# A change to a kernel

A Trainium2 kernel in raw Bass. Each change is traced through the code before it is run; then its result is given, and at the end why.

## The inputs

From the reference program:

~~~python
D_MODEL = 1024
BATCH = 1
SEQ = 256
DEPTH = 1
CHUNK = 64
CONV_A_GROUPS = 8
CONV_A_GROUP_DIM = D_MODEL // 16
CONV_A_DIM = CONV_A_GROUPS * CONV_A_GROUP_DIM
CONV_A_WIDTH = 3
DN_HEADS = 4
DN_HEAD_DIM = D_MODEL // 8
DN_DIM = DN_HEADS * DN_HEAD_DIM
DN_CONV_WIDTH = 4
MIX_DIM = CONV_A_DIM + DN_DIM
IN_PROJ_DIM = 3 * CONV_A_DIM + 4 * DN_DIM + 2 * DN_HEADS
N_GROUPS = 4
EXPERTS_PER_GROUP = 8
N_EXPERTS = N_GROUPS * EXPERTS_PER_GROUP
TOP_K = 2
EXPERT_FF = D_MODEL // 2
MOE_BLOCK = 128
EPS = 1e-6
DEPTH_2 = 2
N_EVEN = (DEPTH_2 + 1) // 2
N_ODD = DEPTH_2 // 2
RET_HEADS = 4
RET_DV = D_MODEL // 2 // RET_HEADS
RET_DK = RET_DV
ROPE_BASE = 10000.0
GLA_HEADS = 4
GLA_DV = D_MODEL // 2 // GLA_HEADS
GLA_DK = GLA_DV // 2
GLA_RANK = 16
GLA_TAU = 16.0
AB_IN = sum(AB_SIZES)
HGRN_DK = 128
HGRN_HEADS = D_MODEL // HGRN_DK
HGRN_DV = D_MODEL // HGRN_HEADS
C_IN = 4 * D_MODEL
D_FF = ((8 * D_MODEL // 3 + 255) // 256) * 256
N_EXPERTS_2 = 8
_drawn_inputs = setup_inputs
def setup_inputs(seed=0):
    out = dict(first_inputs(seed))
    for name, value in second_inputs(seed + 1).items():
        if name != "x":
            out[name + "_2"] = value
    return out
def setup_inputs(seed=0):
    import zlib
    import numpy as np
    out = dict(_drawn_inputs(seed))
    spreads = {}
    factors = {'norm_mix_g_2': 2.91,
     'norm_ffn_g_2': 9.13,
     'final_norm_g_2': 8.076,
     'gla_b_a2_2': 4.074,
     'ret_norm_g_2': 22.853,
     'gla_norm_g_2': 8.0,
     'hgrn_lb_logits_2': 8.0,
     'hgrn_norm_g_2': 30.417}
    for name, (base, spread) in spreads.items():
        noise = np.random.default_rng([zlib.crc32(name.encode()), seed]).standard_normal(out[name].shape)
        drawn = base * np.exp(spread * noise) if base else spread * noise
        out[name] = __import__('jax').numpy.asarray(drawn.astype(out[name].dtype))
    for name, factor in factors.items():
        out[name] = (out[name] * factor).astype(out[name].dtype)
    return out
~~~

## The kernel

This version passes the check below. Parts that the changes do not touch are left out, as marked.

~~~python
from contextlib import ExitStack
import concourse.bass as bass
from concourse import mybir
import numpy as np
F32 = mybir.dt.float32
F32R = mybir.dt.float32r
I32 = mybir.dt.int32
ALU = mybir.AluOpType
ACT = mybir.ActivationFunctionType
AX_X = mybir.AxisListType.X
EXP_LN = "natural_log_exp_and_others"
P = 128
T = 256
NT = T // P
D = 1024
KC = D // P
CH = 64
NCH = T // CH
H4 = 4
HC = H4 * T
PIECE = 4096
SLOTS = 7
DENSE_SLOTS = 5
TOKENS, HIS = 5, 6
LEVELS = (32, 16, 8, 4, 2, 1)
# ... lines 26 to 32 left out
C_HALF = C_RETK + H4
# ... lines 34 to 36 left out
CONSTS = C_SMALL_END
# ... lines 38 to 46 left out
SMALLS = _at
# ... lines 48 to 60 left out
        both = p // (2 * s) == f // (2 * s)
# ... lines 62 to 72 left out
class Steps:
    def __init__(self, sem, label, known, found):
        self.sem, self.label, self.known, self.found, self.n = sem, label, known, found, 0
    def step(self):
        self.n += 1
        return self.sem, 1
    def name(self, what):
        assert (self.label, what) not in self.found, (self.label, what)
        self.found[self.label, what] = self.n
    def at(self, what):
        return self.sem, self.known[self.label, what] if self.known else 1
    def last(self, back=0):
        return self.sem, self.n - back
def program(nc, known, A, upto=99):
    found = {}
    ctx = ExitStack()
    with ctx:
        def sb(name, shape, dt=F32):
            return ctx.enter_context(nc.sbuf_tensor(name, shape, dt))
        def sem(name):
            return ctx.enter_context(nc.semaphore(name))
        def steps(label):
            return Steps(sem(label), label, known, found)
# ... lines 96 to 103 left out
        consts = sb("consts", [P, CONSTS])
        small = sb("small", [P, SMALLS])
# ... lines 106 to 111 left out
        psum = ctx.enter_context(nc.psum_tensor("psum", [P, 8, 512], F32))
# ... lines 113 to 115 left out
        before = consts[:, C_BEFORE:C_BEFORE + P]
        def level_mask(n):
            return consts[:, C_LEVEL + n * P:C_LEVEL + (n + 1) * P]
        def param(name, n=1, at=0):
            return small[:, SMALL[name] + at:SMALL[name] + at + n]
# ... lines 121 to 123 left out
        def carve_r(at, n):
            part = 0
# ... lines 126 to 129 left out
            return arena_r[part][:, at:at + n]
        def bank(b, n=1):
            return psum[:, b:b + n, :].rearrange("p b c -> p (b c)")
        def per_head(ap):
            return ap.rearrange("p (h t) -> p h t", h=H4)
        def inst(ap, h, t):
            return ap[:, h * T + t * P:h * T + t * P + P]
        def spread(mask, n=8):
            return mask.unsqueeze(1).to_broadcast([P, n, P])
# ... lines 139 to 144 stand in the diff
        loaded_positions = sem("loaded_positions")
        out_written = sem("out_written")
        stages = ("mix1", "route1", "mix2", "ffn", "hgrn", "route2", "final")
        V = {s: steps(f"{s}_vector") for s in stages}
        S = {s: steps(f"{s}_scalar") for s in stages}
# ... lines 150 to 152 left out
        for m in ("moe1", "moe2"):
            moe_sems[m] = {w: sem(f"{m}_{w}") for w in (
# ... lines 155 to 157 left out
        gathered_lo, hiddenT_lo = sem("moe2_gathered_lo"), sem("moe2_hiddenT_lo")
        weights_hi, weights_lo = sem("moe2_weights_hi"), sem("moe2_weights_lo")
# ... lines 160 to 180 left out
        for half in range(2):
# ... lines 182 to 211 left out
        a_pos = carve(tail_at + HC * 8, T).bitcast(I32)
        block = ctx.enter_context(nc.Block())
# ... lines 214 to 225 stand in the diff
                    elif wait_before is not None:
                        wait_before(slot)
                    if name.startswith("ffn_gu"):
                        for half, (src, k, w) in enumerate(view):
                            sp.dma_start(ring[:, slot, :].rearrange("p (k a n) -> p k a n", a=2, n=256)[:, :, half, :],
                                         src).then_inc(landed[part][slot], 16)
                    else:
                        send(view, slot, landed[part][slot])
            send_part("one", ONE)
            if upto == 1:
                sp.wait_ge(*V["mix1"].at("x_out1"))
                sp.dma_start(A["out"], xT[:, :, :]).then_inc(out_written, 16)
                sp.wait_ge(out_written, 16)
# ... lines 239 to 243 left out
            for s in range(6):
                if s < DENSE_SLOTS:
                    last = max(n for n in range(n_one) if n % DENSE_SLOTS == s)
                    sp.wait_ge(*piece_used(ONE[last][0]))
                else:
                    sp.wait_ge(*piece_used("z"))
                w, k, n = ((wg1, KC, FF1), (wu1, KC, FF1), (wd1, 4, D))[s // 2]
                send((w[s % 2].rearrange("(k p) n -> p k n", p=P), k, n), s, landed["moe1"][s])
            sp.wait_ge(*V["route1"].at("trips"))
            trips1 = sp.value_load(trips[0:1, 0:1], min_val=PAIRS, max_val=PAIRS * PASSES1)
            pair_reg = sp.alloc_register("pair")
            with sp.Fori(1, trips1) as i:
# ... lines 256 to 258 left out
                for s in range(6):
                    sp.wait_ge(moe_sems["moe1"][("gate_done", "up_done", "down_done")[s // 2]], i + 1)
                    send(moe1_piece(expert[s % 2], s), s, landed["moe1"][s])
            def after_moe1(slot):
                if slot < 6:
                    sp.wait_ge(moe_sems["moe1"][("gate_done", "up_done", "down_done")[slot // 2]], trips1 + 1)
            if upto == 2:
                sp.wait_ge(moe_sems["moe1"]["spread_added"], trips1 * 4 + 5)
                sp.dma_start(A["out"], xT[:, :, :]).then_inc(out_written, 16)
                sp.wait_ge(out_written, 16)
                return
            sp.wait_ge(moe_sems["moe1"]["spread_added"], trips1 * 4 + 5)
            sp.dma_start(a_pos, A["positions"]).then_inc(loaded_positions, 16)
            for up_, mark in ((3, ("mix2", "x_out2")), (4, ("ffn", "x")), (5, ("hgrn", "x_out3"))):
                if upto == up_:
# ... lines 274 to 276 left out
                    sp.wait_ge(*V[mark[0]].at(mark[1]))
                    sp.dma_start(A["out"], xT[:, :, :]).then_inc(out_written, 16)
                    sp.wait_ge(out_written, 16)
# ... lines 280 to 318 left out
        def norm_scalar(act, st, tag, waits):
# ... lines 320 to 322 left out
            for half in range(2):
                sq = SQ[:, half * 1024:(half + 1) * 1024]
                nc.scalar.activation(sq.rearrange("p (k t) -> p k t", t=T), xT[:, half * 4:half * 4 + 4, :],
                                     ACT.Square).then_inc(*s.step())
                s.name(f"{tag}_sq{half}")
            act.wait_ge(*E[st].at(f"{tag}_sum"))
            nc.scalar.activation(RSTD, bank(7)[:, 0:T], ACT.Ln, bias=eps_col, scale=1.0 / D).then_inc(*s.step())
            act.wait_ge(*s.last())
            nc.scalar.activation(RSTD, RSTD, ACT.Exp, scale=-0.5).then_inc(*s.step())
            s.name(f"{tag}_rstd")
        def norm_tensor(pe, st, tag, waits=()):
            for w in waits:
# ... lines 335 to 342 left out
        def norm_vector(v, st, tag, gain, out, name, waits=()):
            v.wait_ge(*S[st].at(f"{tag}_rstd"))
            for w in waits:
# ... lines 346 to 353 left out
        proj_count = [0]
# ... lines 355 to 361 left out
        def tokens_hi(act, st, tag="h"):
            for half in range(2):
                act.wait_ge(*V[st].at(tag if half else f"{tag}_first"))
                ks = slice(4 * half, 4 * half + 4)
                nc.scalar.activation(tok[0][:, ks, :], hT[:, ks, :], ACT.Copy).then_inc(*S[st].step())
                S[st].name(f"tok_hi{half}")
        def round_next(act, st, part, names, name, half):
            after = names[names.index(name) + 1]
# ... lines 370 to 378 left out
        def weights_hi_of(act, st, part, name, quarters, before=None):
            n = order[part].index(name)
            _, landed_sem, value = piece(part, name)
            w = ring[:, n % DENSE_SLOTS, :].rearrange("p (k n) -> p k n", n=512)
            act.wait_ge(landed_sem, value)
            for q in quarters:
                if before is not None:
                    act.wait_ge(*E[st].at(f"{before}_q{q}"))
# ... lines 387 to 408 stand in the diff
                        pe.wait_ge(*wait)
                pe.wait_ge(*G[st].at(f"{name}_lo{q}"))
                c = slice(q * P, (q + 1) * P)
                for k in range(KC):
                    mm = three(bank(b0 + half)[:, j * T:(j + 1) * T], (w_hi[:, k, c], lo[:, k, c]),
                               (tok[0][:, k, :], tok[1][:, k, :]), k == 0, k == KC - 1)
                mm.then_inc(*E[st].step())
                E[st].name(f"{name}_q{q}")
# ... lines 417 to 428 stand in the diff
                    if half == 0:
                        for wait in free(t):
                            pe.wait_ge(*wait)
                    ts = slice(t * P, (t + 1) * P)
                    for k in range(KC):
                        mm = three(bank(b0 + t)[:, c], (tok[0][:, k, ts], tok[1][:, k, ts]),
                                   (w_hi[:, k, c], lo[:, k, c]), k == 0, k == KC - 1)
                    mm.then_inc(*E[st].step())
                    if half == 1:
                        E[st].name(f"{name}_{t}")
# ... lines 439 to 444 stand in the diff
                self.src = src.rearrange("p (k t) -> p k t", t=T)
                self.waits = waits
            def block(self, b, chunks, first):
                wt, _, _ = piece(self.part, f"{self.tag}_{b // 4}")
                w = wt.rearrange("p (k n) -> p k n", n=512)
                for k in chunks:
                    mm = nc.tensor.matmul(bank(b // 2)[:, (b % 2) * T:(b % 2 + 1) * T],
                                          w[:, k, (b % 4) * P:(b % 4 + 1) * P], self.src[:, k, :],
                                          start=(first and k == chunks[0] and b % 2 == 0),
                                          stop=(not first and k == chunks[-1]), skip_group_check=True)
                return mm
            def fill(self, n):
                for _ in range(n):
                    if self.done == 8:
                        return
                    if self.done == 0:
                        for w in self.waits:
                            self.pe.wait_ge(*w)
                    if self.done % 4 == 0:
                        _, landed_sem, value = piece(self.part, f"{self.tag}_{self.done // 4}")
                        self.pe.wait_ge(landed_sem, value)
                    self.block(self.done, self.early, True)
                    self.done += 1
# ... lines 468 to 479 left out
        PROJ3 = [f"h{w}{half}" for half in range(2) for w in "fqig"] + ["out3_0", "out3_1"]
        def free_by(st, names, name, marks):
            n = names.index(name)
            return (lambda half: []) if n < 2 else (lambda half: marks(names[n - 2], half))
# ... lines 484 to 487 left out
        base = 3120 + 3 * HC + 3072
# ... lines 489 to 493 left out
        m1_sq = m1_mt
        base += 2 * HC
        m1_AT = carve(base, HC)
        m1_vb, m1_kbg, m1_kd = (carve(base + HC * (1 + n), HC) for n in range(3))
        base += 4 * HC
        m1_S = [carve(base, 512), carve(base + 512, 512)]
        base += 1024
        m1_g = carve(base, 128)
        base += 128
        m1_expG, m1_kb, m1_DT = (carve(HC * n, HC) for n in range(3))
        m1_LT = m1_kb
# ... lines 505 to 511 stand in the diff
        def ht(ap):
            return ap.rearrange("p (h t) -> p h t", t=NT)
# ... lines 514 to 523 stand in the diff
                    mm = nc.tensor.matmul(bank(6)[:, t * 8:t * 8 + 8], hT[:, k, t * P:(t + 1) * P], tail[:, k, :],
# ... lines 525 to 527 left out
            def proj(name):
# ... lines 529 to 534 stand in the diff
                nc.tensor.matmul(bank(6)[:, 16:24], causal, gcol["g"], start=True, stop=True)
# ... lines 536 to 538 left out
            for h in range(H4):
# ... lines 540 to 609 left out
            for n in range(1, len(LEVELS)):
# ... lines 611 to 625 left out
                for half in range(2):
                    pe.wait_ge(*s.at(f"U{n}_{half}"))
# ... lines 628 to 680 left out
            out.fill(2)
            pe.wait_ge(*s.at("o_sq"))
            for half in range(2):
                mm = nc.tensor.matmul(bank(4 + half), ones[:, :], m1_sq[1][:, half * 512:(half + 1) * 512],
# ... lines 685 to 687 left out
            out.finish(v.at("y"))
# ... lines 689 to 698 stand in the diff
            tokens_hi(act, st)
            act.wait_ge(*v.at("logits"))
            nc.scalar.activation(gcol["t0"], gcol["beta"], ACT.Exp, scale=-1.0).then_inc(*s.step())
            nc.scalar.activation(gcol["t2"], gcol["t1"], ACT.Exp).then_inc(*s.step())
            act.wait_ge(*s.last())
            nc.scalar.activation(gcol["t2"], gcol["t2"], ACT.Ln, bias=1.0).then_inc(*s.step())
            nc.scalar.activation(m1_g[:, 96:100], param("a_log", 4), ACT.Exp).then_inc(*s.step())
            s.name("gates")
            def keep(name, out, func=ACT.Copy):
                b0 = 2 * (PROJ1.index(name) % 2)
                for half in range(2):
                    round_next(act, st, "one", PROJ1, name, half)
                    act.wait_ge(*e.at(f"{name}_{half}"))
                    nc.scalar.activation(out(half), bank(b0 + half).rearrange("p (b t) -> p b t", t=T),
                                         func).then_inc(*s.step())
                    s.name(f"{name}_{half}")
            def two(ap, half):
# ... lines 716 to 722 left out
            nc.scalar.activation(m1_sq[0], m1_ycat[:, 0:HC], ACT.Square).then_inc(*s.step())
# ... lines 724 to 728 left out
            nc.scalar.activation(m1_expG, bank(4, 2), ACT.Exp).then_inc(*s.step())
            s.name("expG")
            act.wait_ge(*v.at("gdiff"))
            nc.scalar.activation(m1_g[:, 64:80], m1_g[:, 64:80], ACT.Exp).then_inc(*s.step())
            s.name("gexp")
            act.wait_ge(*v.at("DT_raw"))
            nc.scalar.activation(m1_DT, m1_DT, ACT.Exp).then_inc(*s.step())
            s.name("DT")
            act.wait_ge(*e.at("ya_sum"))
            nc.scalar.activation(m1_ac, bank(4, 2), ACT.Ln, bias=eps_col, scale=1.0 / CH).then_inc(*s.step())
            s.name("ya_ln")
            act.wait_ge(*s.last())
            nc.scalar.activation(m1_ac, m1_ac, ACT.Exp, scale=-0.5).then_inc(*s.step())
            s.name("ya_rstd")
            keep("z", lambda half: two(m1_sz, half), ACT.Silu)
            for n, w in enumerate("qkv"):
                nc.scalar.activation(m1_conv[:, n * HC:(n + 1) * HC], m1_conv[:, n * HC:(n + 1) * HC],
                                     ACT.Silu).then_inc(*s.step())
                s.name(f"silu_{w}")
            for n, w in enumerate("qk"):
# ... lines 749 to 751 left out
                nc.scalar.activation(m1_sq[n], m1_conv[:, n * HC:(n + 1) * HC], ACT.Square).then_inc(*s.step())
# ... lines 753 to 755 left out
            for n, (w, out, b) in enumerate((("q", m1_X, 4), ("k", m1_Y, 0))):
                act.wait_ge(*e.at(f"{w}_sum"))
                nc.scalar.activation(out, bank(b, 2), ACT.Ln, bias=eps_col).then_inc(*s.step())
                act.wait_ge(*s.last())
                nc.scalar.activation(out, out, ACT.Exp, scale=-0.5).then_inc(*s.step())
                s.name(f"{w}_rstd")
            act.wait_ge(*e.at("X0"))
            nc.scalar.activation(m1_X, bank(4, 2), ACT.Copy).then_inc(*s.step())
            s.name("X0")
            for n in range(1, len(LEVELS)):
                for half in range(2):
                    act.wait_ge(*e.at(f"U{n}_{half}"))
                    if n > 1:
                        act.wait_ge(*e.at(f"Z{n - 1}_{half}"))
                    nc.scalar.activation(m1_U[:, half * 512:(half + 1) * 512], bank(4 + half), ACT.Copy)\
                        .then_inc(*s.step())
                    s.name(f"U{n}_{half}")
            act.wait_ge(*e.at("wT"))
# ... lines 774 to 783 stand in the diff
            act.wait_ge(*s.last())
            nc.scalar.activation(m1_X, m1_X, ACT.Exp, scale=-0.5).then_inc(*s.step())
            s.name("o_rstd")
# ... lines 787 to 792 stand in the diff
                if n == 1:
# ... lines 794 to 801 left out
        def mixer1_vector(dve):
            st = "mix1"
            e, s, v = E[st], S[st], V[st]
# ... lines 805 to 814 stand in the diff
            dve.wait_ge(*e.at("tail"))
            lg = bank(6)[:, 0:16].rearrange("p (t n) -> p n t", n=8)
            nc.vector.tensor_copy(ht(gcol["beta"]), lg[:, 0:4, :]).then_inc(*v.step())
            nc.vector.tensor_tensor(ht(gcol["t3"]), lg[:, 4:8, :],
                                    param("dt_bias", 4).unsqueeze(2).to_broadcast([P, H4, NT]), ALU.add)\
# ... lines 820 to 829 left out
            nc.vector.reciprocal(gcol["beta"], gcol["t0"]).then_inc(*v.step())
# ... lines 831 to 854 left out
            for n, w in enumerate("qkv"):
                for half in range(2):
                    dve.wait_ge(*s.at(f"{w}_{half}"))
# ... lines 858 to 937 left out
            for n in range(1, len(LEVELS)):
                last = n == len(LEVELS) - 1
                for half in range(2):
                    dve.wait_ge(*e.at(f"Z{n}_{half}"))
# ... lines 942 to 951 left out
            for c in range(NCH):
# ... lines 953 to 959 left out
                if c < NCH - 1:
# ... lines 961 to 963 left out
                    for h in range(H4):
# ... lines 965 to 971 left out
                    v.name(f"S{c}")
# ... lines 973 to 979 stand in the diff
            add_residual(dve, st, "out1")
        def add_residual(dve, st, tag):
            for b in range(4):
                dve.wait_ge(*E[st].at(f"{tag}_{b // 2}_{b % 2}"))
# ... lines 984 to 998 left out
        HALF = PIECE // 2
        class Moe:
            def __init__(self, name, st, part, per, slots, experts, units, groups, gain, router, cell):
                self.name, self.st, self.part, self.per, self.slots = name, st, part, per, slots
                self.experts, self.units, self.groups, self.gain, self.router = experts, units, groups, gain, router
                self.n_router = experts + groups
                self.iters, self.passes = experts // per, T // slots
                self.width = experts * self.passes + 2 * per
                self.cell = trips[0:1, cell:cell + 1]
                self.sem = moe_sems[name]
                self.slot = r_slot[:, 0:NT * self.width].rearrange("p (t c) -> p t c", t=NT)
                self.gate = r_gate[:, 0:NT * self.width].rearrange("p (t c) -> p t c", t=NT)
# ... lines 1011 to 1071 left out
            def do(ins):
                ins.then_inc(*v.step())
                dve.wait_ge(*v.last())
# ... lines 1075 to 1360 left out
        def moe2_tensor(pe):
# ... lines 1362 to 1373 left out
            def gate_or_up(i, what, u):
                m_ = MOE2_ORDER.index((what, u))
                out = bank(m.banks(u)["gu".index(what)])
                for half in range(2):
# ... lines 1378 to 1380 left out
                    lo = ring_r[m_ % SLOTS][:, half * HALF:(half + 1) * HALF].rearrange("p (k n) -> p k n", n=512)
# ... lines 1382 to 1409 left out
            def down(i, u):
# ... lines 1411 to 1414 left out
                for half in range(2):
# ... lines 1416 to 1418 left out
                    lo = ring_r[m_ % SLOTS][:, half * HALF:(half + 1) * HALF].rearrange("p (f n) -> p f n", n=D)
# ... lines 1420 to 1592 left out
        c_w = [carve(0, HC), carve(HC, HC)]
        c_qt, c_kt, c_AT = (carve(HC * n, HC) for n in (2, 3, 4))
# ... lines 1595 to 1601 left out
        NL = len(LEVELS)
        class Gated:
            def __init__(self, st, tag, nb, q, k, g, v, gate, y, gain):
                self.st, self.tag, self.nb = st, tag, nb
                self.q, self.k, self.g, self.v, self.gate, self.y, self.gain = q, k, g, v, gate, y, gain
                self.N = nb * T
                self.w = [w[:, 0:self.N] for w in c_w]
                self.kt = c_kt[:, 0:self.N]
                self.padded = nb == 2
# ... lines 1611 to 1619 left out
        def gated_tensor_round(pe, x, n):
            v, tag = V[x.st], x.tag
            b0 = 4 + 2 * (n % 2)
            if n == 0:
                pe.wait_ge(*v.at(tag + "ready"))
                scores(pe, x, "r0", x.k, c_qt if x.padded else x.q, b0)
            else:
                pe.wait_ge(*v.at(f"{tag}q{n}"))
                pe.wait_ge(*G[x.st].at(f"{tag}k{n}"))
                if n >= 2:
                    pe.wait_ge(*v.at(f"{tag}taken{n - 2}"))
                scores(pe, x, f"r{n}", x.kt, c_qt, b0)
        def gated_scalar_round(act, x, n):
            s, v = S[x.st], V[x.st]
            w = x.w[n % 2]
            act.wait_ge(*v.at(f"{x.tag}d{n}"))
            nc.scalar.activation(w, w, ACT.Abs).then_inc(*s.step())
            act.wait_ge(*s.last())
            nc.scalar.activation(w, w, ACT.Exp, scale=-1.0).then_inc(*s.step())
            s.name(f"{x.tag}w{n}")
        def gated_pool_round(pool, x, n):
            pool.wait_ge(*S[x.st].at(f"{x.tag}w{n}"))
            if n >= 2:
                pool.wait_ge(*E[x.st].at(f"{x.tag}r{n - 1}"))
            nc.gpsimd.tensor_tensor(x.kt, x.k, x.w[n % 2], ALU.mult).then_inc(*G[x.st].step())
            G[x.st].name(f"{x.tag}k{n}")
# ... lines 1646 to 1655 left out
        def scaled_queries(dve, x, w, scale=1.0):
# ... lines 1657 to 1665 left out
        def gated_vector_round(dve, x, n):
            e, s, v = E[x.st], S[x.st], V[x.st]
            tag = x.tag
            if n < NL:
                if n >= 1:
                    dve.wait_ge(*v.last())
                gated_difference(dve, x, n + 1)
            if n >= 1:
                dve.wait_ge(*s.at(f"{tag}w{n}"))
                if n >= 2 or x.padded:
                    dve.wait_ge(*e.at(f"{tag}r{n - 1}"))
                scaled_queries(dve, x, x.w[n % 2])
                v.name(f"{tag}q{n}")
                take_scores(dve, x, n - 1)
# ... lines 1680 to 1705 left out
        def gated_scalar_end(act, x):
            s, v = S[x.st], V[x.st]
            tag = x.tag
            act.wait_ge(*v.at(tag + "last"))
            nc.scalar.activation(x.w[1], x.g, ACT.Exp).then_inc(*s.step())
            s.name(tag + "eg")
            nc.scalar.activation(x.w[0], x.w[0], ACT.Abs).then_inc(*s.step())
            act.wait_ge(*s.last())
            nc.scalar.activation(x.w[0], x.w[0], ACT.Exp, scale=-1.0).then_inc(*s.step())
            s.name(tag + "el")
            for b in range(x.N // 512):
                act.wait_ge(*E[x.st].at(f"{tag}kr{b}"))
                for half in range(2):
                    nc.scalar.activation(c_kd[half][:, b * 512:(b + 1) * 512], bank(4 + b), ACT.Copy,
                                         scale=consts[:, C_HALF + half:C_HALF + half + 1]).then_inc(*s.step())
            s.name(tag + "kd")
        def gated_pool_end(pool, x):
            pool.wait_ge(*S[x.st].at(x.tag + "el"))
            nc.gpsimd.tensor_tensor(x.kt, x.k, x.w[0], ALU.mult).then_inc(*G[x.st].step())
            G[x.st].name(x.tag + "kl")
        def gated_tensor_end(pe, x, out=None):
            e, v = E[x.st], V[x.st]
            pe.wait_ge(*G[x.st].at(x.tag + "kl"))
            pe.wait_ge(*v.at(f"{x.tag}taken{NL}"))
            k_rows(pe, x, x.kt)
            attend_tensor(pe, x, out)
# ... lines 1732 to 1739 left out
        def attend_tensor(pe, x, out=None):
# ... lines 1741 to 1757 left out
            for c in range(NCH):
# ... lines 1759 to 1765 left out
                for h in range(H4):
# ... lines 1767 to 1770 left out
                    mm = nc.tensor.matmul(o, value(h, t), inst(c_AT, h, t)[:, off:off + CH],
# ... lines 1772 to 1774 left out
            if out:
                out.fill(2)
            pe.wait_ge(*s.at(tag + "osq"))
            for half in range(2):
                mm = nc.tensor.matmul(bank(4 + half), ones[:, :], c_w[0][:, half * 512:(half + 1) * 512],
# ... lines 1780 to 1786 stand in the diff
                if c > 1:
                    dve.wait_ge(*e.at(f"{tag}o{c - 1}"))
                for h in range(H4):
# ... lines 1790 to 1792 left out
                    else:
                        nc.vector.scalar_tensor_tensor(c_S[c % 2][:, hs], c_S[(c - 1) % 2][:, hs], decay(h, c),
                                                       bank(4 + c % 2)[:, hs], ALU.mult, ALU.add)\
# ... lines 1796 to 1803 stand in the diff
            v.name(tag + "y")
            dve.wait_ge(*v.last())
# ... lines 1806 to 1826 stand in the diff
                s.name(f"{name}_{half}")
        def halves(ap):
            return lambda half: ap[:, half * 512:(half + 1) * 512]
# ... lines 1830 to 1837 left out
        def mixer2_tensor(pe):
# ... lines 1839 to 1848 left out
            def proj(name, rows_=False):
                (project_rows if rows_ else project)(
                    pe, st, "two", name, free_by(st, PROJ2, name, lambda n, half: [s.at(f"{n}_{half}")]))
# ... lines 1852 to 1893 left out
        def mixer2_scalar(act, waits):
# ... lines 1895 to 1906 left out
            def keep(name, out, **kw):
                keep_banks(act, st, name, PROJ2, B2, out, **kw)
# ... lines 1909 to 1941 left out
            for b in range(2):
                act.wait_ge(*e.at(f"akr{b}"))
                for half in range(2):
                    for h in (2 * b, 2 * b + 1):
                        nc.scalar.activation(c_kd[half][:, h * T:(h + 1) * T],
                                             bank(4 + b)[:, (h % 2) * T:(h % 2 + 1) * T], ACT.Copy,
                                             scale=c_retk[:, half * 4 + h:half * 4 + h + 1]).then_inc(*s.step())
# ... lines 1949 to 1966 left out
            def do(ins):
                ins.then_inc(*v.step())
                dve.wait_ge(*v.last())
# ... lines 1970 to 2048 left out
        def ffn_unit(n):
# ... lines 2050 to 2052 left out
            _, landed_sem, value = piece("two", name)
# ... lines 2054 to 2063 left out
        def ffn_tensor(pe):
# ... lines 2065 to 2068 left out
            def gate_or_up(n, a, c):
                _, lo, hi, _, name = ffn_unit(n)
# ... lines 2071 to 2077 left out
            def down(n, c):
                _, lo, hi, _, name = ffn_unit(n)
# ... lines 2080 to 2103 left out
        def ffn_scalar(act):
            st = "ffn"
            e, s, v = E[st], S[st], V[st]
            def split(n):
                src, _, hi, landed_at, _ = ffn_unit(n)
# ... lines 2109 to 2113 left out
            def hidden_hi(c):
# ... lines 2115 to 2117 left out
                nc.scalar.activation(f_hid_hi[c % 2], f_hid[c % 2], ACT.Copy).then_inc(*s.step())
                s.name(f"hid_hi{c}")
            def after(what, c):
                if what == "g":
# ... lines 2122 to 2124 left out
                    nc.scalar.activation(f_silu[c % 2], bank(2 * (c % 2)), ACT.Silu).then_inc(*s.step())
# ... lines 2126 to 2136 left out
        def ffn_weights_lo(dve, n):
            src, lo, hi, _, _ = ffn_unit(n)
            dve.wait_ge(*S["ffn"].at(f"w_hi{n}"))
            nc.vector.tensor_tensor(lo, src, hi.bitcast(F32), ALU.subtract).then_inc(*V["ffn"].step())
            V["ffn"].name(f"w_lo{n}")
        def ffn_vector(dve):
# ... lines 2143 to 2153 left out
            def after(what, c):
# ... lines 2155 to 2174 left out
        HG = []
        for half in range(2):
            g_, k_, q_, v_, gate_ = (carve(tail_at + HC * (5 * half + n), HC) for n in range(5))
            HG.append(Gated("hgrn", f"h{half}", 4, q_, k_, g_, v_, gate_, y_cat[:, half * HC:(half + 1) * HC],
                            param("hgrn_g")))
        def hgrn_tensor(pe):
            st = "hgrn"
# ... lines 2182 to 2198 stand in the diff
                if n >= 2:
                    out.fill(1)
            gated_tensor_end(pe, HG[1], out)
            out.finish(v.at("h1y"))
        def hgrn_scalar(act):
            st = "hgrn"
            e, s, v = E[st], S[st], V[st]
            act.preload_act_table_set(EXP_LN)
            weights_hi_of(act, st, "two", "hf0", range(4))
            norm_scalar(act, st, "n", [V["ffn"].at("x")])
            tokens_hi(act, st)
            act.wait_ge(*v.at("lbdiff"))
            nc.scalar.activation(c_small[:, 40:56], c_small[:, 40:56], ACT.Exp).then_inc(*s.step())
# ... lines 2212 to 2263 stand in the diff
            def do(ins):
                ins.then_inc(*v.step())
                dve.wait_ge(*v.last())
            lb = param("lb", 16)
# ... lines 2268 to 2274 left out
            norm_vector(dve, st, "n", param("mix2_g", 8, 8), hT, "h")
# ... lines 2276 to 2278 left out
            do(nc.vector.reciprocal(m, m))
            do(nc.vector.tensor_tensor(l0, l0, m, ALU.mult))
            do(nc.vector.tensor_tensor(l1, l1, m, ALU.mult))
            do(nc.vector.tensor_tensor(l1, l1, l0, ALU.add))
# ... lines 2283 to 2294 stand in the diff
                    nc.vector.scalar_tensor_tensor(x.k[:, hs], x.k[:, hs], c_omlb[:, n:n + 1], x.g[:, hs],
                                                   ALU.mult, ALU.mult).then_inc(*v.step())
                dve.wait_ge(*v.last())
                for h in range(H4):
                    hs = slice(h * T, (h + 1) * T)
                    n = half * H4 + h
                    nc.vector.tensor_scalar(x.g[:, hs], x.g[:, hs], c_omlb[:, n:n + 1], c_lb[:, n:n + 1],
                                            ALU.mult, ALU.add).then_inc(*v.step())
                v.name(f"h{half}f")
            def second(half):
                x = HG[half]
# ... lines 2306 to 2325 stand in the diff
            attend_vector(dve, HG[1], decay)
            add_residual(dve, st, "out3")
        def final_tensor(pe):
            norm_tensor(pe, "final", "n")
        def final_scalar(act, waits):
            act.preload_act_table_set(EXP_LN)
            norm_scalar(act, "final", "n", waits)
        def final_vector(dve):
            norm_vector(dve, "final", "n", param("final2_g", 8), hT, "h")
        @block.tensor
        def _(pe):
# ... lines 2337 to 2356 left out
        def _(act):
# ... lines 2358 to 2377 left out
        def _(pool):
# ... lines 2379 to 2386 left out
        def _(dve):
# ... lines 2388 to 2409 left out
def laid_out(inputs):
# ... lines 2411 to 2420 left out
    parts = {
# ... lines 2422 to 2438 left out
def write_out(nc, known, arrays, upto=99):
    A = {n: nc.dram_tensor(f"in_{n}", a.shape, mybir.dt.from_np(a.dtype), kind="ExternalInput").ap()
         for n, a in arrays.items()}
    A["out"] = nc.dram_tensor("out_0", (P, KC, T), F32, kind="ExternalOutput").ap()
# ... lines 2443 to 2447 left out
    core = {"target_bir_lowering": False, "num_devices": 1, "dynamic_dma_scratch_size": 1024}
# ... lines 2449 to 2454 left out
~~~

## The check

Each version is built for the chip and then run in the instruction-level simulator with its race detector on. The run must end, and the outputs must be finite and agree with the reference within bounds. A version can fail by a data race, a semaphore race, a deadlock, NaN or inf, wrong values, a read of memory that it has not written, or a refusal by the build. The simulator fills memory that was never written with NaN and refuses most reads of bytes that still belong to an earlier tile. The race detector takes semaphore waits and drains, with what follows from them, as order. Queue order serves between TensorE's matmuls and transposes, except in the row-tile case below; on another engine it does not order a compute instruction's write after an earlier compute instruction's read, whatever the distance. It also counts as data races, when nothing orders them, two engines on one PSUM bank and 32-partition quadrant, reads included; two matmuls from different row tiles of one tiling mode into one bank and quadrant; and two Pool instructions in which different Q7 cores both read or both write the same 16 partitions, the cores being counted from each operand's start partition. A wait on an engine's compute instruction covers its earlier compute instructions. Most reads of SBUF or PSUM bytes last written under another tensor's name are refused, padding included.

## Change 1, to the kernel above

~~~diff
--- before.py
+++ after.py
@@ -139,6 +139,7 @@
         def blocks(ap):
             return ap.rearrange("p (n i) -> p n i", i=P)
         loaded_small = sem("loaded_small")
+        loaded_consts = sem("loaded_consts")
         loaded_x = sem("loaded_x")
         landed = {part: [sem(f"{part}_landed_{s}") for s in range(SLOTS)]
                   for part in ("one", "moe1", "two", "moe2")}
@@ -214,12 +215,15 @@
         @block.sync
         def _(sp):
             sp.dma_start(xT[:, :, :], A["xT"]).then_inc(loaded_x, 16)
+            sp.dma_start(small[:, :], A["small"]).then_inc(loaded_small, 16)
             def send(view, slot, landed_sem):
                 src, k, n = view
                 sp.dma_start(ring[:, slot, 0:k * n].rearrange("p (k n) -> p k n", n=n), src)\
                     .then_inc(landed_sem, 16)
             def send_part(part, pieces, wait_before=None):
                 for n, (name, view) in enumerate(pieces):
+                    if part == "one" and n == 1:
+                        sp.dma_start(consts[:, :], A["consts"]).then_inc(loaded_consts, 16)
                     slot = n % DENSE_SLOTS
                     if n >= DENSE_SLOTS:
                         sp.wait_ge(*piece_used(pieces[n - DENSE_SLOTS][0]))
@@ -387,22 +391,22 @@
                 c = slice(q * P, (q + 1) * P)
                 nc.scalar.activation(w_hi[:, :, c], w[:, :, c], ACT.Copy).then_inc(*S[st].step())
                 S[st].name(f"{name}_hi{q}")
-        def weights_lo_of(pool, st, part, name):
+        def weights_lo_of(pool, st, part, name, quarters=range(4)):
             n = order[part].index(name)
             w = ring[:, n % DENSE_SLOTS, :].rearrange("p (k n) -> p k n", n=512)
             lo = ring_r[n % DENSE_SLOTS][:, :].rearrange("p (k n) -> p k n", n=512)
-            for q in range(4):
+            for q in quarters:
                 pool.wait_ge(*S[st].at(f"{name}_hi{q}"))
                 c = slice(q * P, (q + 1) * P)
                 nc.gpsimd.tensor_tensor(lo[:, :, c], w[:, :, c], w_hi[:, :, c].bitcast(F32), ALU.subtract)\
                     .then_inc(*G[st].step())
                 G[st].name(f"{name}_lo{q}")
-        def project(pe, st, part, name, free):
+        def project(pe, st, part, name, free, quarters=range(4)):
             lo = ring_r[slot_of(part, name)][:, :].rearrange("p (k n) -> p k n", n=512)
             b0 = 2 * (proj_count[0] % 2)
-            proj_count[0] += 1
+            proj_count[0] += 3 in quarters
             pe.wait_ge(*V[st].at("tok_lo"))
-            for q in range(4):
+            for q in quarters:
                 half, j = q // 2, q % 2
                 if j == 0:
                     for wait in free(half):
@@ -417,12 +421,12 @@
                 if j == 1:
                     E[st].name(f"{name}_{half}")
             return b0
-        def project_rows(pe, st, part, name, free):
+        def project_rows(pe, st, part, name, free, quarters=range(4)):
             lo = ring_r[slot_of(part, name)][:, :].rearrange("p (k n) -> p k n", n=512)
             b0 = 2 * (proj_count[0] % 2)
-            proj_count[0] += 1
+            proj_count[0] += 3 in quarters
             pe.wait_ge(*V[st].at("tok_lo"))
-            for half in range(2):
+            for half in sorted({q // 2 for q in quarters}):
                 pe.wait_ge(*G[st].at(f"{name}_lo{2 * half + 1}"))
                 c = slice(half * 256, (half + 1) * 256)
                 for t in range(NT):
@@ -439,6 +443,14 @@
                 for q in (2 * half, 2 * half + 1):
                     E[st].name(f"{name}_q{q}")
             return b0
+        class ProjectionFill:
+            def __init__(self, proj, name):
+                self.proj, self.name, self.done = proj, name, 0
+            def fill(self, n):
+                for _ in range(n):
+                    if self.done < 4:
+                        self.proj(self.name, (self.done,))
+                        self.done += 1
         class OutProjection:
             def __init__(self, pe, st, part, tag, src, early, waits):
                 self.pe, self.st, self.part, self.tag, self.early, self.done = pe, st, part, tag, early, 0
@@ -505,7 +517,6 @@
         m1_X, m1_Y, m1_U = (carve(3120 + 3 * HC + 3072 + HC * n, HC) for n in range(3))
         m1_kd2 = m1_expG
         m1_u, m1_wT = m1_mt
-        m1_o = m1_U
         m1_q, m1_k, m1_v = (m1_conv[:, n * HC:(n + 1) * HC] for n in range(3))
         gcol = {n: m1_g[:, 8 * i:8 * i + 8] for i, n in enumerate(
             ("beta", "g", "gc", "gl", "t0", "t1", "t2", "t3", "egc", "kdec0", "kdec1", "bg"))}
@@ -514,10 +525,10 @@
         def mixer1_tensor(pe):
             st = "mix1"
             e, s, v = E[st], S[st], V[st]
-            pe.wait_ge(loaded_small, 32)
             pe.wait_ge(*v.at("ready"))
             norm_tensor(pe, st, "n")
             pe.wait_ge(*v.at("h"))
+            pe.wait_ge(loaded_small, 16)
             tail = param("tail1", 64).rearrange("p (k n) -> p k n", n=8)
             for t in range(NT):
                 for k in range(KC):
@@ -529,6 +540,7 @@
                 project(pe, st, "one", name, free_by(st, PROJ1, name, lambda n, half: [s.at(f"{n}_{half}")]))
             for name in ("a_h", "a_c", "a_b", "q"):
                 proj(name)
+            pe.wait_ge(loaded_consts, 16)
             pe.wait_ge(*v.at("g"))
             gv = ht(gcol["g"])
             for h in range(1):
@@ -689,10 +701,9 @@
         def mixer1_scalar(act):
             st = "mix1"
             e, s, v = E[st], S[st], V[st]
-            act.dma_start(small[:, :], A["small"]).then_inc(loaded_small, 16)
-            act.dma_start(consts[:, :], A["consts"]).then_inc(loaded_small, 16)
             act.preload_act_table_set(EXP_LN)
             act.wait_ge(loaded_x, 16)
+            act.wait_ge(loaded_small, 16)
             act.wait_ge(*v.at("ready"))
             norm_scalar(act, st, "n", [])
             weights_hi_of(act, st, "one", "a_h", range(4))
@@ -774,10 +785,7 @@
             nc.scalar.activation(m1_wT, bank(0, 2), ACT.Copy).then_inc(*s.step())
             s.name("wT")
             act.wait_ge(*e.at(f"o{NCH - 1}"))
-            nc.scalar.activation(m1_o, bank(6, 2), ACT.Copy).then_inc(*s.step())
-            s.name("o")
-            act.wait_ge(*s.last())
-            nc.scalar.activation(m1_sq[1], m1_o, ACT.Square).then_inc(*s.step())
+            nc.scalar.activation(m1_sq[1], bank(6, 2), ACT.Square).then_inc(*s.step())
             s.name("o_sq")
             act.wait_ge(*e.at("o_sum"))
             nc.scalar.activation(m1_X, bank(4, 2), ACT.Ln, bias=eps_col, scale=1.0 / P).then_inc(*s.step())
@@ -787,6 +795,7 @@
         def mixer1_pool(pool):
             st = "mix1"
             g, v = G[st], V[st]
+            pool.wait_ge(loaded_consts, 16)
             for name in PROJ1[:-2]:
                 weights_lo_of(pool, st, "one", name)
             for n in range(1, len(LEVELS)):
@@ -805,10 +814,11 @@
             nc.vector.memset(ones[:, :], 1.0).then_inc(*v.step())
             nc.vector.memset(eps_col, EPS).then_inc(*v.step())
             v.name("ready")
-            dve.wait_ge(loaded_small, 32)
+            dve.wait_ge(loaded_small, 16)
             norm_vector(dve, st, "n", param("mix_g", 8), hT, "h")
             tokens_lo(dve, st)
             dve.wait_ge(*v.last())
+            dve.wait_ge(loaded_consts, 16)
             nc.vector.memset(m1_convin[:, :, 0:3], 0.0).then_inc(*v.step())
             nc.vector.memset(m1_ahx[:, :, 0:2], 0.0).then_inc(*v.step())
             v.name("pads")
@@ -973,7 +983,7 @@
                     dve.wait_ge(*v.last())
             dve.wait_ge(*s.at("o_rstd"))
             yb = m1_ycat[:, HC:2 * HC]
-            nc.vector.scalar_tensor_tensor(yb, m1_o, param("dn_g"), m1_X, ALU.mult, ALU.mult).then_inc(*v.step())
+            nc.vector.scalar_tensor_tensor(yb, bank(6, 2), param("dn_g"), m1_X, ALU.mult, ALU.mult).then_inc(*v.step())
             dve.wait_ge(*v.last())
             nc.vector.tensor_tensor(yb, yb, m1_sz, ALU.mult).then_inc(*v.step())
             v.name("y")
@@ -1780,7 +1790,7 @@
                                       start=True, stop=True)
             mm.then_inc(*e.step())
             e.name(tag + "osum")
-        def attend_vector(dve, x, decay):
+        def attend_vector(dve, x, decay, meanwhile=None):
             e, s, v, tag = E[x.st], S[x.st], V[x.st], x.tag
             for c in range(NCH - 1):
                 dve.wait_ge(*e.at(f"{tag}Sp{c}"))
@@ -1796,8 +1806,10 @@
                             .then_inc(*v.step())
                 v.name(f"{tag}S{c}")
                 dve.wait_ge(*v.last())
+            if meanwhile:
+                meanwhile()
             dve.wait_ge(*s.at(tag + "orstd"))
-            nc.vector.scalar_tensor_tensor(x.y, c_AT, x.gain, c_w[1], ALU.mult, ALU.mult).then_inc(*v.step())
+            nc.vector.scalar_tensor_tensor(x.y, bank(6, 2), x.gain, c_w[1], ALU.mult, ALU.mult).then_inc(*v.step())
             dve.wait_ge(*v.last())
             dve.wait_ge(*s.at(tag + "gate"))
             nc.vector.tensor_tensor(x.y, x.y, x.gate, ALU.mult).then_inc(*v.step())
@@ -1806,21 +1818,17 @@
         def attend_scalar(act, x):
             e, s, tag = E[x.st], S[x.st], x.tag
             act.wait_ge(*e.at(f"{tag}o{NCH - 1}"))
-            nc.scalar.activation(c_AT, bank(6, 2), ACT.Copy).then_inc(*s.step())
-            act.wait_ge(*s.last())
-            nc.scalar.activation(c_w[0], c_AT, ACT.Square).then_inc(*s.step())
+            nc.scalar.activation(c_w[0], bank(6, 2), ACT.Square).then_inc(*s.step())
             s.name(tag + "osq")
             act.wait_ge(*e.at(tag + "osum"))
             nc.scalar.activation(c_w[1], bank(4, 2), ACT.Ln, bias=eps_col, scale=1.0 / P).then_inc(*s.step())
             act.wait_ge(*s.last())
             nc.scalar.activation(c_w[1], c_w[1], ACT.Exp, scale=-0.5).then_inc(*s.step())
             s.name(tag + "orstd")
-        def keep_banks(act, st, name, names, base, out, func=ACT.Copy, scale=1.0, blocks_=True, waits=()):
+        def keep_banks(act, st, name, names, base, out, func=ACT.Copy, scale=1.0, parts=range(2)):
             e, s = E[st], S[st]
             b0 = 2 * ((base + names.index(name)) % 2)
-            for w in waits:
-                act.wait_ge(*w)
-            for half in range(2):
+            for half in parts:
                 round_next(act, st, "two", names, name, half)
                 act.wait_ge(*e.at(f"{name}_{half}"))
                 nc.scalar.activation(out(half), bank(b0 + half), func, scale=scale).then_inc(*s.step())
@@ -2182,17 +2190,20 @@
             e, s, v = E[st], S[st], V[st]
             norm_tensor(pe, st, "n")
             pe.wait_ge(*v.at("h"))
-            def proj(name):
+            def proj(name, quarters=range(4)):
                 (project_rows if name[1] == "i" else project)(
-                    pe, st, "two", name, free_by(st, PROJ3, name, lambda n, half: [s.at(f"{n}_{half}")]))
-            for what in "fqig":
+                    pe, st, "two", name, free_by(st, PROJ3, name, lambda n, half: [s.at(f"{n}_{half}")]), quarters)
+            for what in "fqi":
                 proj(f"h{what}0")
-            for n, what in enumerate("fqig"):
-                gated_tensor_round(pe, HG[0], 2 * n)
-                proj(f"h{what}1")
-                if 2 * n + 1 <= NL:
-                    gated_tensor_round(pe, HG[0], 2 * n + 1)
-            gated_tensor_end(pe, HG[0])
+            gated_tensor_round(pe, HG[0], 0)
+            n = 1
+            for name in ("hg0", "hf1", "hq1"):
+                for half in range(2):
+                    proj(name, (2 * half, 2 * half + 1))
+                    gated_tensor_round(pe, HG[0], n)
+                    n += 1
+            proj("hi1")
+            gated_tensor_end(pe, HG[0], ProjectionFill(proj, "hg1"))
             out = OutProjection(pe, st, "two", "out3", y_cat, range(4), [v.at("h0y"), s.at("hg1_1")])
             for n in range(NL + 1):
                 gated_tensor_round(pe, HG[1], n)
@@ -2212,52 +2223,61 @@
             s.name("lbexp")
             def keep(half, what, out, **kw):
                 keep_banks(act, st, f"h{what}{half}", PROJ3, B3, out, **kw)
-            def first(half):
-                x = HG[half]
-                keep(half, "f", halves(x.k), func=ACT.Exp, scale=-1.0)
+            def log_decay(half):
                 act.wait_ge(*v.at(f"h{half}f"))
-                nc.scalar.activation(x.g, x.g, ACT.Ln).then_inc(*s.step())
+                nc.scalar.activation(HG[half].g, HG[half].g, ACT.Ln).then_inc(*s.step())
                 s.name(f"h{half}ln")
-            first(0)
+            keep(0, "f", halves(HG[0].k), func=ACT.Exp, scale=-1.0)
             keep(0, "q", halves(HG[0].q), func=ACT.Silu)
+            act.preload_act_table_set(EXP_LN)
+            log_decay(0)
             keep(0, "i", halves(HG[0].v))
             s.name("h0v")
-            keep(0, "g", halves(HG[0].gate), func=ACT.Silu)
+            n = 1
+            for half, what, kw in ((0, "g", {}), (1, "f", {"func": ACT.Exp, "scale": -1.0}), (1, "q", {})):
+                for part in range(2):
+                    gated_scalar_round(act, HG[0], n)
+                    keep(half, what, halves({"g": HG[0].gate, "f": HG[1].k, "q": HG[1].q}[what]), parts=(part,), **kw)
+                    n += 1
+            act.wait_ge(*s.last())
+            nc.scalar.activation(HG[1].q, HG[1].q, ACT.Silu).then_inc(*s.step())
+            s.name("hq1_silu")
+            nc.scalar.activation(HG[0].gate, HG[0].gate, ACT.Silu).then_inc(*s.step())
             s.name("h0gate")
             act.preload_act_table_set(EXP_LN)
-            gated_scalar_round(act, HG[0], 1)
-            first(1)
-            gated_scalar_round(act, HG[0], 2)
-            gated_scalar_round(act, HG[0], 3)
-            keep(1, "q", halves(HG[1].q))
-            gated_scalar_round(act, HG[0], 4)
-            gated_scalar_round(act, HG[0], 5)
             keep(1, "i", halves(HG[1].v))
             s.name("h1v")
-            gated_scalar_round(act, HG[0], 6)
+            gated_scalar_end(act, HG[0])
+            log_decay(1)
             keep(1, "g", halves(HG[1].gate))
-            nc.scalar.activation(HG[1].q, HG[1].q, ACT.Silu).then_inc(*s.step())
-            s.name("hq1_1b")
-            act.wait_ge(*s.at("hg1_1"))
-            nc.scalar.activation(HG[1].gate, HG[1].gate, ACT.Silu).then_inc(*s.step())
-            s.name("h1gate")
-            act.preload_act_table_set(EXP_LN)
-            gated_scalar_end(act, HG[0])
             attend_scalar(act, HG[0])
             for n in range(1, NL + 1):
                 gated_scalar_round(act, HG[1], n)
+                if n == 2:
+                    nc.scalar.activation(HG[1].gate, HG[1].gate, ACT.Silu).then_inc(*s.step())
+                    s.name("h1gate")
+                    act.preload_act_table_set(EXP_LN)
             gated_scalar_end(act, HG[1])
             attend_scalar(act, HG[1])
         def hgrn_pool(pool):
-            names = PROJ3[:-2]
-            for name in names[:5]:
-                weights_lo_of(pool, "hgrn", "two", name)
-            for half in range(2):
-                for n in range(1, NL + 1):
-                    gated_pool_round(pool, HG[half], n)
-                    if half == 0 and n % 2 and n < 6:
-                        weights_lo_of(pool, "hgrn", "two", names[5 + n // 2])
-                gated_pool_end(pool, HG[half])
+            def lo(name, quarters=range(4)):
+                weights_lo_of(pool, "hgrn", "two", name, quarters)
+            for name in ("hf0", "hq0", "hi0"):
+                lo(name)
+            lo("hg0", (0, 1))
+            n = 1
+            for name, after in (("hg0", "hf1"), ("hf1", "hq1"), ("hq1", "hi1")):
+                gated_pool_round(pool, HG[0], n)
+                lo(name, (2, 3))
+                gated_pool_round(pool, HG[0], n + 1)
+                lo(after, (0, 1))
+                n += 2
+            lo("hi1", (2, 3))
+            gated_pool_end(pool, HG[0])
+            lo("hg1")
+            for n in range(1, NL + 1):
+                gated_pool_round(pool, HG[1], n)
+            gated_pool_end(pool, HG[1])
         def hgrn_vector(dve):
             st = "hgrn"
             e, s, v = E[st], S[st], V[st]
@@ -2283,12 +2303,16 @@
             do(nc.vector.tensor_tensor(c_lb, l1, l0, ALU.subtract))
             do(nc.vector.tensor_scalar(c_omlb, c_lb, -1.0, 1.0, ALU.mult, ALU.add))
             do(nc.vector.tensor_scalar(c_lb, c_lb, 1e-19, None, ALU.max))
-            def first(half):
+            def forget_start(half):
                 x = HG[half]
                 dve.wait_ge(*s.at(f"hf{half}_1"))
                 do(nc.vector.tensor_scalar(x.k, x.k, BIG, None, ALU.min))
                 do(nc.vector.tensor_scalar(x.g, x.k, 1.0, None, ALU.add))
-                do(nc.vector.reciprocal(x.g, x.g))
+            def forget_reciprocal(half, h0, n):
+                g = HG[half].g[:, h0 * T:(h0 + n) * T]
+                do(nc.vector.reciprocal(g, g))
+            def forget_end(half):
+                x = HG[half]
                 for h in range(H4):
                     hs = slice(h * T, (h + 1) * T)
                     n = half * H4 + h
@@ -2306,20 +2330,27 @@
                 dve.wait_ge(*s.at(f"h{half}ln"))
                 cumulate(dve, x)
                 dve.wait_ge(*v.last())
-                dve.wait_ge(*s.at("hq0_1" if half == 0 else "hq1_1b"))
+                dve.wait_ge(*s.at("hq0_1" if half == 0 else "hq1_silu"))
                 do(nc.vector.tensor_scalar(x.q, x.q, float(P) ** -0.5, None, ALU.mult))
                 v.name(f"h{half}ready")
-            first(0)
+            forget_start(0)
+            forget_reciprocal(0, 0, H4)
+            forget_end(0)
             second(0)
-            gated_vector_round(dve, HG[0], 0)
-            first(1)
-            for n in range(1, NL + 1):
+            for n in range(NL + 1):
                 gated_vector_round(dve, HG[0], n)
+                if n == 4:
+                    forget_start(1)
+                    forget_reciprocal(1, 0, 1)
+                elif n == 5:
+                    forget_reciprocal(1, 1, 2)
+                elif n == 6:
+                    forget_reciprocal(1, 3, 1)
             gated_vector_end(dve, HG[0])
+            forget_end(1)
             def decay(h, c):
                 return c_decay[:, h * 4 + c:h * 4 + c + 1]
-            attend_vector(dve, HG[0], decay)
-            second(1)
+            attend_vector(dve, HG[0], decay, lambda: second(1))
             for n in range(NL + 1):
                 gated_vector_round(dve, HG[1], n)
             gated_vector_end(dve, HG[1])
~~~

### Trace

1. Hunks in order.
- New semaphore `loaded_consts`. SP now loads `small` after `xT`, and `consts` after the first weight piece. The ACT loads are removed.
- `weights_lo_of`, `project` and `project_rows` take `quarters`; `proj_count` advances only on quarter 3. `ProjectionFill` is new.
- mixer1: `m1_o` is removed. ACT squares `bank(6, 2)` and VectorE multiplies from it. Waits on `loaded_small` become 16, and waits on `loaded_consts` 16 are added on PE, Pool and DVE.
- `attend_vector` takes `meanwhile`, run before the `orstd` wait, and reads `bank(6, 2)` where it read `c_AT`. `attend_scalar` squares `bank(6, 2)` directly.
- `keep_banks` takes `parts`.
- hgrn: PE, ACT, Pool and DVE orders are reworked. `second(1)` moves into `attend_vector(HG[0])` as `meanwhile`.

2. Loads. `loaded_small` gets one 16 and is waited at 16 by ACT, DVE and PE. `loaded_consts` gets one 16. Each semaphore has one DMA, so 16 means all of it landed, as the DMA page of the Trainium skill says of the full increment. The `tail1` read follows `pe.wait_ge(loaded_small, 16)`, and the `causal` matmul follows `pe.wait_ge(loaded_consts, 16)`. The `dma_start` of `consts` needs `part == "one" and n == 1`, which occurs once. Closed on the printed reads.

3. mixer1 output. `scalar_tensor_tensor(yb, bank(6, 2), param("dn_g"), m1_X, ...)` has one PSUM tensor input and one SBUF tensor input; the PSUM page allows one PSUM tensor input. The output is in SBUF. ACT read banks 6 and 7 for `o_sq`, and DVE reads them after `o_rstd`, a later ACT step, so the two readers do not collide. PE's `o_sum` uses `bank(4 + half)`. The output projection uses banks `b // 2`, 0 to 3. Closed.

4. Can split projections lose bank parity? `proj("hg0", (0, 1))` leaves the count, and `(2, 3)` adds 1, since `3 in quarters`. The filler calls `(0,)`, `(1,)`, `(2,)`, `(3,)` and adds 1 on the last. Both halves therefore use one `b0`, and `free(half)` is asked at q=0 and q=2. Closed.

5. hgrn rounds, first trip. PE: r0 (banks 4, 5), hg0 q0-1, r1. Pool: lo hg0 0-1, k1, lo hg0 2-3, k2, lo hf1 0-1. ACT: w1, keep g part 0 (rounds hf1 quarters 0-1), w2. DVE: d1 in round 0, d2 at the start of round 1. `hg0_lo0` and `hg0_lo1` precede k1, so keep part 0 is not held by w1's consumers. k2 needs w2 and r1; w2 needs d2 and hg0_0. No cycle.

6. Middle trip. PE: hf1 q0-1, r3, hf1 q2-3, r4. Pool: k3, lo hf1 2-3, k4, lo hq1 0-1. ACT: w3, keep f part 0, w4, keep f part 1. DVE round 4 issues d5, then waits for w4 and r3, then `forget_start(1)` waits `hf1_1`. That needs hf1 q2-3, which PE issues before r4. Closed. Last trip: PE has hq1 0-1, r5, hq1 2-3, r6, `hi1`; Pool has k5, lo hq1 2-3, k6, lo hi1 0-1, then 2-3. `w6` follows keep q part 0 and needs d6 from DVE round 5. Closed.

7. Gate SiLU without its old wait: at n=2 ACT reads `HG[1].gate`, written by `keep(1, "g")`. `gated_scalar_round` contains `act.wait_ge(*s.last())` after Abs, which covers those copies. The SiLU of `HG[0].gate` and `HG[1].q` follows `act.wait_ge(*s.last())`. EXP_LN is loaded again afterwards. Closed.

8. Can the filler hang? ACT runs `keep(1, "g")` before `attend_scalar(HG[0])`, and PE waits `osq` after `out.fill(2)`. All four quarters must be issued before that wait, so two must come from earlier calls in `attend_tensor`. Its lines 1741 to 1757 and 1759 to 1765 are left out, so this stays open and is not guessed at.

9. The `meanwhile` move. Old DVE order: `attend_vector(HG[0])` waited `s.at(tag + "orstd")`, then `second(1)` named `h1ready`. So `h1ready` implied ACT had finished `activation(c_w[1], bank(4, 2), ACT.Ln, ...)`. New order: state updates, `second(1)` with `v.name(f"h{half}ready")`, then the `orstd` wait. What does `second(1)` wait on? Printed: `h1ln` and `hq1_silu`. ACT's order is `hq1_silu`, `keep(1, "i")`, `gated_scalar_end`, `log_decay(1)` giving `h1ln`, `keep(1, "g")`, `attend_scalar(HG[0])`. Both marks precede the Ln that reads banks 4 and 5.

10. Who writes banks 4 and 5 next? PE finishes `gated_tensor_end(pe, HG[0], ...)` with the ones matmuls into `bank(4 + half)`, marking `h0osum`. It constructs `OutProjection`, whose waits are only taken inside `fill` at `done == 0`. Then comes `gated_tensor_round(pe, HG[1], 0)`: `pe.wait_ge(*v.at(tag + "ready"))`, then `scores(pe, x, "r0", x.k, x.q, b0)` with `b0 = 4 + 2 * (0 % 2) = 4`. The scores take `H4 * T` = 1024 columns, banks 4 and 5. Is PE ordered after ACT's Ln by another route? Its last wait on ACT was `h0osq`, the step before the Ln. `h1ready` no longer carries `orstd`. `out.fill(1)` with `hg1_1` and `h0y` starts only at n=2. The body of `scores` is left out, but it is a general routine given only banks and operands, and its caller carries the waits for bank reuse (`taken{n - 2}`).

11. Size of the window. ACT's Ln starts on `h0osum`; PE, with `h1ready` likely met long before, starts r0 right behind the same matmuls. The TensorE write and the ScalarE read meet in the same bank and quadrants. The PSUM page says that pairing is not arbitrated and reports `PSUM_COLLISION`; the race detector counts it. Even staggered, the overwritten mean square has no order against its reader.

12. Do banks 6 and 7 suffer likewise? DVE's read of `bank(6, 2)` for `h0y` precedes `h1q1` on DVE. PE's r1, the next write there, waits `h1q1`, and a wait on an engine's compute instruction covers its earlier compute instructions. Closed. The first fill writes banks 0 and 1 after `hg1_1`, which covers ACT's earlier copies. Closed.

13. Weighing. The loads, the quarter splitting, the interleaving and the bank 6/7 reads hold. The filler count cannot be settled. The printed lines show that moving `second(1)` ahead of the `orstd` wait removed the only visible link between ACT's Ln read of banks 4-5 and HG[1]'s round 0 writes. The forecast is a data race on those PSUM banks, with a hang from too few fills as the lesser possibility.

Verdict before the run: it fails with a data race (chance of passing: 10 in 100).

### Result

The version failed with a data race.

~~~text
PsumBankConflict: PSUM bank conflict (core 0): Activation READ(psum) and the earlier PE WRITE(psum) both use PSUM bank 4, partitions 0-31, and nothing orders them: the earlier instruction is PE instruction #5729 and engine Activation is only synchronized with PE instructions through #5725.
Prior Instruction I-5392 :  PE Matmult out=[dt.float32@psum_set+2432:[[4096, 128], [1, 128]]] in=[dt.float32@arena_set+17792:[[20700, 128], [1, 128]], dt.float32@arena_set+16768:[[20700, 128], [1, 128]]] start_tensor_calc=True stop_tensor_calc=True tile_size=(128, 128) tile_position=(0, 0) 
Current Instruction I-7275 : ACT Activation wait:S[hgrn_tensor]>=50 out=[dt.float32@arena_set+1024:[[20700, 128], [1, 1024]]] in=[dt.float32@psum_set+2048:[[4096, 128], [1, 1024]], dt.float32@zero1_set:[[4, 128], [1, 1]], 0.0078125, 0] func=ActivationFunctionType.Ln  update:S[hgrn_scalar]++1
~~~

## Trying a fix

Steps 9 to 11 found it: ACT's Ln (I-7275, scale 0.0078125) reads banks 4-5 while HG[1]'s r0, PE #5729 at 2432, writes bank 4; ACT knows PE only through #5725. PE must wait for `h0orstd` before that round; delaying `second(1)` would undo its move.

~~~diff
--- before.py
+++ after.py
@@ -2206,4 +2206,5 @@
             gated_tensor_end(pe, HG[0], ProjectionFill(proj, "hg1"))
             out = OutProjection(pe, st, "two", "out3", y_cat, range(4), [v.at("h0y"), s.at("hg1_1")])
+            pe.wait_ge(*s.at("h0orstd"))
             for n in range(NL + 1):
                 gated_tensor_round(pe, HG[1], n)
~~~

The `h0orstd` step follows the Ln on ACT, so the wait orders every r0 write to banks 4 and 5 after that read. ACT reaches the step from `h0osum`, which PE has already issued, so no cycle forms, and no count changes. What remains is a hidden fault: `second(1)` now runs beside `attend_scalar`, and if the left-out `cumulate` uses `c_w` as scratch, a race shows there. This is the main doubt. Chance of passing: 80 in 100.

The patched version passed the check.

The patch cures the fault: the passing run confirms that the wait orders round 0 after the Ln, and it raised none of the races that the forecast feared around `cumulate`, a doubt that rested on left-out lines. The patched version was not run on a chip. It keeps `second(1)` early on DVE and gives up only round 0 of `HG[1]` on PE beside ACT's Ln and Exp. Only the Ln reads the banks; the wait holds round 0 through the Exp as well, because the Ln step has no name to wait on.

## Why change 1 failed

The check counts two engines on one PSUM bank and quadrant without order as a data race, and the PSUM page of the Trainium skill asks for a semaphore guard by bank and quadrant. Before the change, DVE waited for `orstd` before `second(1)`, so `h1ready` also told PE that the Ln was done.

A chip is exposed too: by the PSUM page such a collision raises an error and can return wrong data, and an early write would replace the sums. Not run.

The trace in hindsight. The real cause was reached. Steps 9 and 10 decided it.

Two false statements, both harmless. Step 12: "The first fill writes banks 0 and 1". `out.fill(1)` at n=2 runs `block(0, ...)`, and `bank(b // 2)` is bank 0 only.

Step 8 stayed open on left-out lines. ACT reached the Ln in the failing run, so HG[0]'s filler did not hang there; the patched version keeps the same filler and ran to its end. Step 10 calls `scores` "given only banks and operands", but the printed call also passes `x` and a label, and `x.st` and `x.tag` would let it find a semaphore mark. The step thus relied on the unseen body having no wait of its own that orders the pair, and the message confirms that nothing did.

To carry over. When work that ends in a "ready" mark moves ahead of a wait, list what that mark used to imply for other engines, and check each buffer they reuse after it, PSUM banks included, against the earlier reads and writes of it.
